# GQA rotary embedding: the half-swap moved from a TensorE permutation matmul to SBUF-to-SBUF DMAs, with new semaphores and a signed sine table

A Trainium2 kernel in raw Bass, reviewed for correctness before it was run.

## The reference

~~~python
import math
import jax, jax.numpy as jnp
from jax import lax
import numpy as np
D_MODEL = 1024
BATCH = 1
SEQ = 512
DEPTH = 2
GRID_W = 64
Q_BLOCK = 128
NORM_EPS = 1e-6
ROPE_THETA = 10000.0
HY_D = 256
HY_ORDER = 2
HY_EMB = 33
HY_BANDS = (HY_EMB - 1) // 2
HY_FILTER_HIDDEN = 64
HY_DECAY_TARGET = 1e-2
HY_FAST_DECAY_PCT = 0.3
HY_SLOW_DECAY_PCT = 1.5
GQA_HEADS = 8
GQA_KV_HEADS = 2
GQA_HEAD_DIM = 64
MLA_HEADS = 4
MLA_Q_RANK = 256
MLA_KV_RANK = 128
MLA_NOPE_DIM = 64
MLA_ROPE_DIM = 32
MLA_V_DIM = 64
D_MIX = HY_D + GQA_HEADS * GQA_HEAD_DIM + MLA_HEADS * MLA_V_DIM
D_FF = 2816
IN_SPLITS = ((HY_ORDER + 1) * HY_D, GQA_HEADS * GQA_HEAD_DIM, GQA_KV_HEADS * GQA_HEAD_DIM,
             GQA_KV_HEADS * GQA_HEAD_DIM, MLA_Q_RANK, MLA_KV_RANK, MLA_ROPE_DIM)
D_IN = 1952
kernel_name = 'hybrid_hyena_gqa_mla_encoder'
F32 = jnp.float32
def rms_norm(x, g):
    xf = x.astype(F32)
    y = xf * lax.rsqrt(jnp.mean(xf * xf, axis=-1, keepdims=True) + NORM_EPS)
    return (y * g.astype(F32)).astype(x.dtype)
def dwconv3(x, w, b):
    xp = jnp.pad(x, ((0, 0), (1, 1), (0, 0)))
    return xp[:, :-2] * w[0] + xp[:, 1:-1] * w[1] + xp[:, 2:] * w[2] + b
def axial_rope_tables(row_idx, col_idx, rot_dim):
    n_axis = rot_dim // 4
    inv = ROPE_THETA ** (-jnp.arange(n_axis, dtype=F32) / n_axis)
    ang = jnp.concatenate([row_idx[:, None].astype(F32) * inv,
                           col_idx[:, None].astype(F32) * inv], axis=-1)
    return jnp.cos(ang), jnp.sin(ang)
def apply_rope(x, cos, sin):
    x1, x2 = jnp.split(x.astype(F32), 2, axis=-1)
    return jnp.concatenate([x1 * cos - x2 * sin, x1 * sin + x2 * cos], axis=-1).astype(x.dtype)
def hyena_position_features(L):
    t = jnp.linspace(0.0, 1.0, L, dtype=F32)[:, None]
    w = 2.0 * math.pi * jnp.arange(L, dtype=F32)[:, None] / L
    f = jnp.linspace(1e-4, HY_BANDS - 1, HY_BANDS, dtype=F32)[None, :]
    z = jnp.concatenate([t, jnp.cos(f * w), -jnp.sin(f * w)], axis=-1)
    max_decay = math.log(HY_DECAY_TARGET) / HY_FAST_DECAY_PCT
    min_decay = math.log(HY_DECAY_TARGET) / HY_SLOW_DECAY_PCT
    deltas = jnp.linspace(min_decay, max_decay, HY_D, dtype=F32)
    window = jnp.exp(-t * jnp.abs(deltas)[None, :])
    return z, window
def hyena_filters(z, window, w1, b1, f1, w2, b2, f2, w3):
    h = jnp.sin(f1.astype(F32) * (z @ w1.astype(F32) + b1.astype(F32)))
    h = jnp.sin(f2.astype(F32) * (h @ w2.astype(F32) + b2.astype(F32)))
    h = (h @ w3.astype(F32)).reshape(-1, HY_ORDER, 2, HY_D)
    return h * window[:, None, None, :]
def bidir_fftconv(u, h_fwd, h_bwd, skip):
    L = u.shape[1]
    k = jnp.concatenate([h_fwd, h_bwd[::-1]], axis=0)
    uf = jnp.fft.rfft(u.astype(F32), n=2 * L, axis=1)
    kf = jnp.fft.rfft(k, axis=0)
    y = jnp.fft.irfft(uf * kf[None], n=2 * L, axis=1)[:, :L]
    return (y + u.astype(F32) * skip.astype(F32)).astype(u.dtype)
def hyena_mixer(u, conv_w, conv_b, filters, skip):
    uc = dwconv3(u, conv_w, conv_b)
    v, x1, x2 = jnp.split(uc, 3, axis=-1)
    z = v
    for i, gate in enumerate((x1, x2)):
        z = gate * bidir_fftconv(z, filters[:, i, 0], filters[:, i, 1], skip[i])
    return z
def gqa_attention(q, k, v, scale):
    B, L, Hq, d = q.shape
    Hkv = k.shape[2]
    G = Hq // Hkv
    nb = L // Q_BLOCK
    qb = q.reshape(B, nb, Q_BLOCK, Hkv, G, d).transpose(1, 0, 3, 4, 2, 5)
    def one_block(qi):
        s = jnp.einsum('bkgqd,bskd->bkgqs', qi, k, preferred_element_type=F32) * scale
        p = jax.nn.softmax(s, axis=-1).astype(v.dtype)
        return jnp.einsum('bkgqs,bskd->bkgqd', p, v)
    o = lax.map(one_block, qb)
    return o.transpose(1, 0, 4, 2, 3, 5).reshape(B, L, Hq * d)
def mla_attention(q_nope, q_pe, k_nope, k_pe, v, scale):
    B, L, H, dn = q_nope.shape
    dr = q_pe.shape[-1]
    dv = v.shape[-1]
    nb = L // Q_BLOCK
    qn = q_nope.reshape(B, nb, Q_BLOCK, H, dn).transpose(1, 0, 3, 2, 4)
    qr = q_pe.reshape(B, nb, Q_BLOCK, H, dr).transpose(1, 0, 3, 2, 4)
    def one_block(args):
        qn_i, qr_i = args
        s = (jnp.einsum('bhqd,bshd->bhqs', qn_i, k_nope, preferred_element_type=F32)
             + jnp.einsum('bhqr,bsr->bhqs', qr_i, k_pe, preferred_element_type=F32)) * scale
        p = jax.nn.softmax(s, axis=-1).astype(v.dtype)
        return jnp.einsum('bhqs,bshd->bhqd', p, v)
    o = lax.map(one_block, (qn, qr))
    return o.transpose(1, 0, 3, 2, 4).reshape(B, L, H * dv)
def setup_inputs(seed: int = 0) -> dict:
    key = jax.random.key(seed)
    ks = jax.random.split(key, 30)
    def nrm(k, shape, scale):
        return jax.random.normal(k, shape, F32) * scale
    def gain(k, n):
        return 1.0 + 0.05 * jax.random.normal(k, (DEPTH, n), F32)
    hy_cols = (HY_ORDER + 1) * HY_D
    return {
        'x': nrm(ks[0], (BATCH, SEQ, D_MODEL), 1.0),
        'mix_pre_norm': gain(ks[1], D_MODEL),
        'w_in': nrm(ks[2], (DEPTH, D_MODEL, D_IN), D_MODEL ** -0.5),
        'hy_conv_w': nrm(ks[3], (DEPTH, 3, hy_cols), 3 ** -0.5),
        'hy_conv_b': nrm(ks[4], (DEPTH, hy_cols), 0.01),
        'hy_filt_w1': nrm(ks[5], (DEPTH, HY_EMB, HY_FILTER_HIDDEN), HY_EMB ** -0.5),
        'hy_filt_b1': nrm(ks[6], (DEPTH, HY_FILTER_HIDDEN), 0.1),
        'hy_filt_freq1': gain(ks[7], HY_FILTER_HIDDEN),
        'hy_filt_w2': nrm(ks[8], (DEPTH, HY_FILTER_HIDDEN, HY_FILTER_HIDDEN), HY_FILTER_HIDDEN ** -0.5),
        'hy_filt_b2': nrm(ks[9], (DEPTH, HY_FILTER_HIDDEN), 0.1),
        'hy_filt_freq2': gain(ks[10], HY_FILTER_HIDDEN),
        'hy_filt_w3': nrm(ks[11], (DEPTH, HY_FILTER_HIDDEN, HY_ORDER * 2 * HY_D), HY_FILTER_HIDDEN ** -0.5),
        'hy_skip': nrm(ks[12], (DEPTH, HY_ORDER, HY_D), 0.5),
        'gqa_q_norm': gain(ks[13], GQA_HEAD_DIM),
        'gqa_k_norm': gain(ks[14], GQA_HEAD_DIM),
        'mla_q_a_norm': gain(ks[15], MLA_Q_RANK),
        'mla_w_uq': nrm(ks[16], (DEPTH, MLA_Q_RANK, MLA_HEADS * (MLA_NOPE_DIM + MLA_ROPE_DIM)), MLA_Q_RANK ** -0.5),
        'mla_kv_a_norm': gain(ks[17], MLA_KV_RANK),
        'mla_w_ukv': nrm(ks[18], (DEPTH, MLA_KV_RANK, MLA_HEADS * (MLA_NOPE_DIM + MLA_V_DIM)), MLA_KV_RANK ** -0.5),
        'hy_out_norm': gain(ks[19], HY_D),
        'gqa_out_norm': gain(ks[20], GQA_HEADS * GQA_HEAD_DIM),
        'mla_out_norm': gain(ks[21], MLA_HEADS * MLA_V_DIM),
        'w_out': nrm(ks[22], (DEPTH, D_MIX, D_MODEL), D_MIX ** -0.5),
        'mix_post_norm': gain(ks[23], D_MODEL),
        'ffn_pre_norm': gain(ks[24], D_MODEL),
        'w_up': nrm(ks[25], (DEPTH, D_MODEL, 2 * D_FF), D_MODEL ** -0.5),
        'ffn_conv_w': nrm(ks[26], (DEPTH, 3, 2 * D_FF), 3 ** -0.5),
        'ffn_conv_b': nrm(ks[27], (DEPTH, 2 * D_FF), 0.01),
        'w_down': nrm(ks[28], (DEPTH, D_FF, D_MODEL), D_FF ** -0.5),
        'ffn_post_norm': gain(ks[29], D_MODEL),
    }
def reference(x, mix_pre_norm, w_in, hy_conv_w, hy_conv_b, hy_filt_w1, hy_filt_b1, hy_filt_freq1,
              hy_filt_w2, hy_filt_b2, hy_filt_freq2, hy_filt_w3, hy_skip, gqa_q_norm, gqa_k_norm,
              mla_q_a_norm, mla_w_uq, mla_kv_a_norm, mla_w_ukv, hy_out_norm, gqa_out_norm,
              mla_out_norm, w_out, mix_post_norm, ffn_pre_norm, w_up, ffn_conv_w, ffn_conv_b,
              w_down, ffn_post_norm):
    B, L, _ = x.shape
    rows = L // GRID_W
    row_idx = jnp.broadcast_to(jnp.arange(rows)[:, None], (rows, GRID_W)).reshape(L)
    col_idx = jnp.broadcast_to(jnp.arange(GRID_W)[None, :], (rows, GRID_W)).reshape(L)
    cos_g, sin_g = axial_rope_tables(row_idx, col_idx, GQA_HEAD_DIM)
    cos_m, sin_m = axial_rope_tables(row_idx, col_idx, MLA_ROPE_DIM)
    z_pos, window = hyena_position_features(L)
    offsets = [int(o) for o in np.cumsum(IN_SPLITS)[:-1]]
    for l in range(DEPTH):
        h = rms_norm(x, mix_pre_norm[l])
        proj = h @ w_in[l]
        hy_in, gq, gk, gv, mq, mkv, mkr = jnp.split(proj, offsets, axis=-1)
        filters = hyena_filters(z_pos, window, hy_filt_w1[l], hy_filt_b1[l], hy_filt_freq1[l],
                                hy_filt_w2[l], hy_filt_b2[l], hy_filt_freq2[l], hy_filt_w3[l])
        y_hy = hyena_mixer(hy_in, hy_conv_w[l], hy_conv_b[l], filters, hy_skip[l])
        q = rms_norm(gq.reshape(B, L, GQA_HEADS, GQA_HEAD_DIM), gqa_q_norm[l])
        k = rms_norm(gk.reshape(B, L, GQA_KV_HEADS, GQA_HEAD_DIM), gqa_k_norm[l])
        q = apply_rope(q, cos_g[:, None, :], sin_g[:, None, :])
        k = apply_rope(k, cos_g[:, None, :], sin_g[:, None, :])
        v = gv.reshape(B, L, GQA_KV_HEADS, GQA_HEAD_DIM)
        y_gqa = gqa_attention(q, k, v, GQA_HEAD_DIM ** -0.5)
        cq = rms_norm(mq, mla_q_a_norm[l])
        qm = (cq @ mla_w_uq[l]).reshape(B, L, MLA_HEADS, MLA_NOPE_DIM + MLA_ROPE_DIM)
        q_nope, q_pe = jnp.split(qm, [MLA_NOPE_DIM], axis=-1)
        q_pe = apply_rope(q_pe, cos_m[:, None, :], sin_m[:, None, :])
        ckv = rms_norm(mkv, mla_kv_a_norm[l])
        kv = (ckv @ mla_w_ukv[l]).reshape(B, L, MLA_HEADS, MLA_NOPE_DIM + MLA_V_DIM)
        k_nope, v_m = jnp.split(kv, [MLA_NOPE_DIM], axis=-1)
        k_pe = apply_rope(mkr, cos_m, sin_m)
        y_mla = mla_attention(q_nope, q_pe, k_nope, k_pe, v_m,
                              (MLA_NOPE_DIM + MLA_ROPE_DIM) ** -0.5)
        groups = jnp.concatenate([rms_norm(y_hy, hy_out_norm[l]),
                                  rms_norm(y_gqa, gqa_out_norm[l]),
                                  rms_norm(y_mla, mla_out_norm[l])], axis=-1)
        x = x + rms_norm(groups @ w_out[l], mix_post_norm[l])
        h = rms_norm(x, ffn_pre_norm[l])
        up = dwconv3(h @ w_up[l], ffn_conv_w[l], ffn_conv_b[l])
        gate, val = jnp.split(up, 2, axis=-1)
        f = (jax.nn.gelu(gate, approximate=True) * val) @ w_down[l]
        x = x + rms_norm(f, ffn_post_norm[l])
    return x
_drawn_inputs = setup_inputs
def setup_inputs(seed=0):
    import zlib
    import numpy as np
    out = dict(_drawn_inputs(seed))
    spreads = {}
    factors = {'ffn_conv_b': 4.513}
    for name, (base, spread) in spreads.items():
        noise = np.random.default_rng([zlib.crc32(name.encode()), seed]).standard_normal(out[name].shape)
        drawn = base * np.exp(spread * noise) if base else spread * noise
        out[name] = __import__('jax').numpy.asarray(drawn.astype(out[name].dtype))
    for name, factor in factors.items():
        out[name] = (out[name] * factor).astype(out[name].dtype)
    return out
~~~

## The kernel before

This version passed the check below.

Parts that the change does not touch are left out, as marked.

~~~python
from contextlib import ExitStack
import concourse.bass as bass
import numpy as np
from concourse import mybir
F32 = mybir.dt.float32
F32R = mybir.dt.float32r
ACT = mybir.ActivationFunctionType
ALU = mybir.AluOpType
AX = mybir.AxisListType
P = 128
DM, T, DEPTH = 1024, 512, 2
DC = DM // P
TC = T // P
GRID_W = 64
EPS = 1e-6
HD, HEMB, HHID = 256, 33, 64
GH, GKV, GD = 8, 2, 64
MH, MQR, MKVR, MN, MR, MV = 4, 256, 128, 64, 32, 64
MD = MN + MR
DFF = 2816
FC = DFF // P
D_IN = 3 * HD + GH * GD + 2 * GKV * GD + MQR + MKVR + MR
NF = T // 2
WIN = -(-D_IN // P)
C_Q = 3 * HD // P
C_K = C_Q + GH * GD // P
C_V = C_K + 1
C_MQ = C_V + 1
C_MKV = C_MQ + MQR // P
C_MKR = C_MKV + 1
assert C_MKR == WIN - 1 and D_IN - C_MKR * P == MR
ITEM = 8
I_OUT = WIN
I_UP = I_OUT + DC
I_DOWN = I_UP + 2 * FC
DOWN_PARTS = [(k, min(ITEM, FC - k)) for k in range(0, FC, ITEM)]
ITEMS = I_DOWN + DC * len(DOWN_PARTS)
assert DEPTH == 2 and DEPTH * HHID == P
assert I_OUT % 2 == 0 and I_UP % 2 == 0 and I_DOWN % 2 == 0 and ITEMS % 2 == 0
PM = {}
# ... lines 41 to 45 left out
PM_A = _at
PM["ffn_w0"], PM["ffn_w1"], PM["ffn_w2"], PM["ffn_b"] = P, P + 2 * FC, 2 * P, 2 * P + 2 * FC
PM_ROWS = [PM_A, 4 * FC, 4 * FC]
PML = 3 * P
MAGIC = 1.5 * 2.0 ** 23
PI2 = (6.28125, 0.0019350051879882812, 3.019916e-07)
PI = 3.1415925
class Chain:
    def __init__(self, eng, sem):
        self.eng, self.sem, self.n = eng, sem, 0
    def do(self, ins):
        ins.then_inc(self.sem, 1)
        self.n += 1
    def join(self):
        self.eng.wait_ge(self.sem, self.n)
def build(nc, a, out):
    ctx = ExitStack()
    with ctx:
        def sb(name, shape, dt=F32, scope=ctx):
            return scope.enter_context(nc.sbuf_tensor(name, shape, dt))
        def sem(name):
            return ctx.enter_context(nc.semaphore(name))
        xT = sb("xT", [P, DC, T])
        raw = sb("raw", [P, 2, ITEM * P])
        wh = sb("wh", [P, 2, ITEM * P], F32R)
        wl = sb("wl", [P, 2, ITEM * P], F32R)
        ident = sb("ident", [P, P])
        ones = sb("ones", [P, P])
        b64 = sb("b64", [P, P])
        perm_g = sb("perm_g", [P, P])
        perm_m = sb("perm_m", [MD, MD])
        rope = sb("rope", [P, 4, T])
        rbc = sb("rbc", [P, T])
        std = sb("std", [P, T])
        rr = sb("rr", [P, 2, T])
        sq = sb("sq", [P, 2, T])
        acc = sb("acc", [P, T])
        yt = sb("yt", [P, 2, T])
        pad = sb("pad", [P, 2, T + 2])
        cv = sb("cv", [P, 2, T])
        pm = sb("pm", [P, DEPTH * PML])
        h2 = sb("h2", [P, T + 4])
# ... lines 88 to 123 left out
        with ExitStack() as s:
            TF = sb("TF", [P, 2, 2, T], F32, s)
            TI = sb("TI", [P, 2, 4, NF], F32, s)
            KP = sb("KP", [P, 2, 2, T], F32, s)
            KM = sb("KM", [P, 2, 2, T], F32, s)
# ... lines 129 to 153 left out
            yh = sb("yh", [P, DC, T], F32R, s)
            yl = sb("yl", [P, DC, T], F32R, s)
            mkf = sb("mkf", [P, MH, T], F32, s)
            mv = sb("mv", [P, TC, 2, 3 * MV], F32, s)
            probT1 = sb("probT1", [P, TC, T], F32, s)
        probT = [probT0, probT1]
        ysave = probT0
        groot = [rbc[:], cv[:, 1, :], rbc[:]]
        ps = ctx.enter_context(nc.psum_tensor("ps", [P, 8, T], F32))
        S = {}
        for name in (
                "ident_in", "fconst_in", "fw2_in", "const_in", "x_in0", "x_in1", "x_in2", "x_in3", "par_in", "w3_in",
                "filt_in", "tab_in", "mla_in", "raw0", "raw1", "out_sem",
                "raw_ok", "const_ok", "x_tr", "x_first", "fst_tr", "par_tr", "par_ok", "f_mm", "f_arg", "f_sin",
                "hi_ready", "lo_ready", "pe_item",
                "x_new", "gh_ready", "gl_ready", "xsq", "xsq_used", "xstat", "rbc_ready",
                "ysq", "ysq_used", "ycopy", "stat_post", "rms_post", "t_ready",
                "evac", "conv1", "conv_done", "nsq", "nstat", "nstd", "nrm", "nperm", "roped", "vtr", "vcopy", "khi", "klo",
                "fc_mm", "fc_done", "fd_mm", "fd_copy", "fd_done",
                "ha_mm", "hu_copy", "he_mm", "ho_mm", "he_copy", "h_prod", "hc_mm", "h_done",
                "q2hi", "q2lo", "s_tile", "nmax", "p_ready", "pt_tile", "pt_act", "pt_dve", "pv", "head_inv", "y_head",
                "mhi", "mlo", "kr_copy", "b7_full", "b7_free",
                "gsq", "gsq_used", "gstat", "gstd", "y_norm", "ygh", "ygl",
                "f_evac", "f_conv1", "f_conv", "f_gelu", "f_prod", "f_hi", "f_lo",
                "o_tr", "o_copy", "dve_self", "act_self"):
            S[name] = sem(name)
        dve_self = S["dve_self"]
        block = ctx.enter_context(nc.Block())
        def one(w, lay):
            return w[bass.ds(lay, 1)]
        SQ_BANKS = [(2, 6), (0, 1)]
        STAT_BANK = [0, 2]
        LAG = 4
        W_BANK = [0, 1, 3] + [(t - 3) % 2 for t in range(3, WIN - 2)] + [4, 5]
        ROOT_BANK = [2] * 6 + [6]
        GROUPS = [(uc, 0, 2, 0), (qf, 0, 4, 2), (cq, 0, 2, 6)]
        B7 = []
        for hh in range(MH):
            B7 += [("q", hh), ("perm", hh), ("k", hh)]
        B7 += [("v", s) for s in range(TC)]
        assert len(B7) == 2 * GH
        HEADS = GH + MH
        @block.sync
        def _(sp):
            tok = a["x"].rearrange("b (c p) d -> p (b c) d", p=P)
            sp.dma_start(ident[:], a["c_ident"]).then_inc(S["ident_in"], 16)
            w_in = a["w_in"].rearrange("l (c p) n -> l p c n", p=P)
            w_out = a["w_out"].rearrange("l (c p) n -> l p c n", p=P)
            w_up = a["w_up"].rearrange("l (c p) n -> l p c n", p=P)
            w_down = a["w_down"].rearrange("l (c p) n -> l p c n", p=P)
            def item(lay, n, src, tiles=ITEM, cols=P):
                slot = item.slot
                item.slot = 1 - slot
                sp.wait_ge(S["lo_ready"], lay * ITEMS + n + 1)
                dst = raw[:, slot, :].rearrange("p (c n) -> p c n", n=P)[:, 0:tiles, 0:cols]
                sp.dma_start(dst, src.rearrange("o p c n -> (o p) c n")).then_inc(S[f"raw{slot}"], 16)
            item.slot = 0
            def x_quarter(i):
                cols = slice(i * DM // 4, (i + 1) * DM // 4)
                sp.dma_start(xio[:, :, cols], tok[:, :, cols]).then_inc(S[f"x_in{i}"], 16)
            x_quarter(0)
            sp.dma_start(zT[:], a["c_z"]).then_inc(S["fconst_in"], 16)
            sp.dma_start(fw1[:], a["hy_filt_w1"].rearrange("l k n -> k l n")).then_inc(S["fconst_in"], 16)
            for i, n in enumerate(("hy_filt_b1", "hy_filt_freq1", "hy_filt_b2", "hy_filt_freq2")):
                sp.dma_start(fst[i:i + 1, :], a[n].rearrange("(o l) n -> o (l n)", o=1)).then_inc(S["fconst_in"], 16)
            x_quarter(1)
            x_quarter(2)
            item(0, 0, w_in[0:1, :, :, 0:P])
            x_quarter(3)
            sp.wait_ge(S["const_ok"], 1)
            for l in range(DEPTH):
                at = slice(l * HHID, (l + 1) * HHID)
                sp.dma_start(fw2[at, at], a["hy_filt_w2"][l]).then_inc(S["fw2_in"], 16)
            stage = pstage[:].rearrange("p (l t) n -> p t l n", t=3)
            g0 = PM["g_out"]
# ... lines 229 to 236 left out
            for row, tile, v in rows:
                sp.dma_start(stage[row:row + v.shape[1] // P, tile, :, :],
                             v.rearrange("l (k p) -> k l p", p=P)).then_inc(S["par_in"], 16)
            for n, m in (("gqa_q_norm", "gq"), ("gqa_k_norm", "gk")):
                for half in range(2):
                    sp.dma_start(stage[PM[m]:PM[m] + 1, 0, :, half * GD:(half + 1) * GD],
                                 a[n].rearrange("(o l) n -> o l n", o=1)).then_inc(S["par_in"], 16)
            item(0, 1, w_in[0:1, :, :, P:2 * P])
            for l in range(DEPTH):
                for lo in range(0, 4 * HD, T):
                    sp.dma_start(w3[l * HHID:(l + 1) * HHID, l, lo:lo + T], a["hy_filt_w3"][l][:, lo:lo + T]
                                 ).then_inc(S["w3_in"], 16)
            for dst, src in ((b64, "c_b64"), (perm_g, "c_perm_g"), (perm_m, "c_perm_m"), (rope, "c_rope")):
                sp.dma_start(dst[:], a[src]).then_inc(S["const_in"], 16)
            sp.wait_ge(S["par_ok"], 3 * DEPTH)
            sp.wait_ge(S["f_sin"], 2)
            for lay in range(DEPTH):
                sp.wait_ge(S["x_new"], lay * 2 * DC + DC)
                sp.dma_start(win[:], a["c_win"]).then_inc(S["filt_in"], 16)
                for i in range(2, 4):
                    item(lay, i, w_in[bass.ds(lay, 1), :, :, i * P:(i + 1) * P])
                sp.dma_start(TF[:], a["c_tf"]).then_inc(S["tab_in"], 16)
                sp.dma_start(TI[:], a["c_ti"]).then_inc(S["tab_in"], 16)
                for i in range(4, WIN - 3, 2):
                    for j in range(2):
                        item(lay, i + j, w_in[bass.ds(lay, 1), :, :, bass.ds((i + j) * P, P)])
                for i in range(WIN - 2, WIN):
                    w = min(P, D_IN - i * P)
                    item(lay, i, w_in[bass.ds(lay, 1), :, :, i * P:i * P + w], cols=w)
                sp.wait_ge(S["h_prod"], lay * 2 + 2)
                sp.dma_start(uqr[:], one(a["mla_w_uq"], lay).rearrange("o (c p) n -> (o p) c n", p=P)).then_inc(S["mla_in"], 16)
                sp.dma_start(ukr[:], one(a["mla_w_ukv"], lay).rearrange("o p n -> (o p) n")).then_inc(S["mla_in"], 16)
                for i in range(2):
                    item(lay, I_OUT + i, w_out[bass.ds(lay, 1), :, :, i * P:(i + 1) * P])
                for i in range(2, DC - 1, 2):
                    for j in range(2):
                        item(lay, I_OUT + i + j, w_out[bass.ds(lay, 1), :, :, bass.ds((i + j) * P, P)])
                for j in range(FC):
                    item(lay, I_UP + 2 * j, w_up[bass.ds(lay, 1), :, :, bass.ds(j * P, P)])
                    item(lay, I_UP + 2 * j + 1, w_up[bass.ds(lay, 1), :, :, bass.ds(DFF + j * P, P)])
                for m in range(0, DC - 1, 2):
                    for j in range(2):
# ... lines 279 to 285 left out
            for c in range(0, DC, 2):
                cols = slice(c * P, (c + 2) * P)
                sp.wait_ge(S["o_copy"], c + 2)
                sp.dma_start(res[:, :, cols], xout[:, :, cols]).then_inc(S["out_sem"], 16)
            sp.wait_ge(S["out_sem"], 16 * (DC // 2))
        @block.gpsimd
        def _(pool):
# ... lines 293 to 343 left out
        def _(act):
            A = nc.scalar.activation
# ... lines 346 to 350 left out
            C = Chain(act, S["act_self"])
            def inverse_root(dst, tmp, src, width, bias=True):
                if bias:
                    C.do(A(tmp, src, ACT.Ln, bias=eps[:, 0:1], scale=1.0 / width))
# ... lines 355 to 382 left out
            def post(lay, b):
                act.wait_ge(S["stat_post"], lay * 2 + b + 1)
                inverse_root(rr[:, 0, :], std[:], ps[:, STAT_BANK[b], :], DM).then_inc(S["rms_post"], 1)
            def sines(k):
                act.wait_ge(S["f_arg"], k + 1)
# ... lines 388 to 406 left out
            for lay in range(DEPTH):
# ... lines 408 to 414 left out
                nsq_n = [0]
                def squares(i, src):
                    act.wait_ge(S["evac"], lay * WIN + i + 1)
                    k = nsq_n[0]
                    nsq_n[0] += 1
                    if k >= 2:
                        act.wait_ge(S["nstat"], lay * 7 + {2: 1, 3: 2, 4: 3, 5: 4, 6: 5, 7: 6}[k])
                    A(sq[:, k % 2, :], src, ACT.Square).then_inc(S["nsq"], 1)
                def root(k, width):
                    if k:
                        act.wait_ge(S["nrm"], lay * 7 + k)
                    act.wait_ge(S["nstat"], lay * 7 + k + 1)
                    inverse_root(rr[:, 0, :], std[:], ps[:, ROOT_BANK[k], :], width).then_inc(S["nstd"], 1)
                def khi():
                    act.wait_ge(S["roped"], lay * 6 + 5)
                    for kv in range(GKV):
                        rows = slice(kv * GD, (kv + 1) * GD)
                        for half in range(2):
                            A(ka[half * GD:(half + 1) * GD, kv, :], cv[rows, 0, :], ACT.Copy).then_inc(S["khi"], 1)
                def q_hi(h):
                    rows = slice((h % 2) * GD, (h % 2 + 1) * GD)
                    if h >= 2:
                        act.wait_ge(S["s_tile"], lay * 4 * HEADS + 4 * (h - 1))
                    A(q2[rows, h % 2, :], qf[rows, h // 2, :], ACT.Copy).then_inc(S["q2hi"], 1)
                def filt_copy(k):
                    act.wait_ge(S["fd_mm"], lay * 8 + 2 * k + 1)
# ... lines 441 to 585 left out
                for j in range(FC):
# ... lines 587 to 596 left out
                    act.wait_ge(S["f_conv"], r * 2 + 1)
                    A(gact[:], cv[:, 0, :], ACT.Gelu_apprx_tanh).then_inc(S["f_gelu"], 1)
                    if j < FC - 1:
                        hi(lay, j * 2 + (I_UP + 5), 1)
# ... lines 601 to 619 left out
        def _(pe):
            mm = nc.tensor.matmul
            def filt_layer(k):
                w, x = (fw1[:].rearrange("k l n -> k (l n)"), zT[:]) if k == 0 else (fw2[:], h1[:])
                mm(ps[:, 6, :], w, x, start=True, stop=True).then_inc(S["f_mm"], 1)
            pe.sem_inc(S["pe_item"], 2)
            pe.wait_ge(S["ident_in"], 16)
# ... lines 627 to 649 left out
            def x_stat(q):
                pe.wait_ge(S["xsq_used"], q * DC + DC)
                mm(ps[:, SQ_BANKS[q % 2][0], :], ones[:], acc[:], start=True, stop=True).then_inc(S["xstat"], 1)
            def stat_post(lay, b):
                pe.wait_ge(S["ysq_used"], (lay * 2 + b + 1) * (DC - 1))
# ... lines 655 to 657 left out
                pe.wait_ge(S["ysq"], (lay * 2 + b + 1) * DC)
                mm(ps[:, bank, :], ones[:], sq[:, (DC - 1) % 2, :], start=False, stop=True).then_inc(S["stat_post"], 1)
            def tiles(lay, n, slot, bank, tile_n, rh, rl, k0, start, stop, cols=P, gate=None, ks=None):
                g = lay * ITEMS + n
                pe.wait_ge(S["hi_ready"], g + 1)
# ... lines 663 to 692 left out
            for lay in range(DEPTH):
# ... lines 694 to 701 left out
                def filt_taps(j):
                    par_, c = divmod(j, 2)
                    if j == 0:
                        pe.wait_ge(S["filt_in"], lay * 16 + 16)
                        pe.wait_ge(S["w3_in"], 16 * 2 * DEPTH)
                    if j >= 2:
# ... lines 708 to 716 left out
                def filt_spec(k):
                    b = 4 + 2 * (k % 2)
                    if k == 0:
                        pe.wait_ge(S["tab_in"], lay * 32 + 32)
                        pe.wait_ge(S["fc_done"], lay * 4 + 4)
                    if k >= 2:
# ... lines 723 to 752 left out
                    pe.wait_ge(S["h_prod"], lay * 2 + o + 1)
                    for cc in range(2):
                        for par_ in range(2):
                            spec = fa if par_ == 0 else fb
                            for k in range(4):
                                ri, fc = divmod(k, 2)
                                lo = fc * HD + cc * P
                                ins = mm(ps[:, 6 + cc, par_ * NF:(par_ + 1) * NF], spec[:, ri, lo:lo + P],
                                         TI[:, par_, k, :], start=(k == 0), stop=(k == 3))
                    ins.then_inc(S["hc_mm"], 1)
                def stat(k, chunks, weights, first_sq):
                    pe.wait_ge(S["nsq"], lay * 8 + first_sq + len(chunks))
                    pe.wait_ge(S["const_in"], 16 * 4)
                    if k:
                        pe.wait_ge(S["nstd"], lay * 7 + k)
                    for n, s_ in enumerate(chunks):
                        ins = mm(ps[:, ROOT_BANK[k], :], weights[:], sq[:, s_, :], start=(n == 0), stop=(n == len(chunks) - 1))
                    ins.then_inc(S["nstat"], 1)
                def permute(k, src):
                    pe.wait_ge(S["nrm"], lay * 7 + k + 1)
                    if k:
                        pe.wait_ge(S["roped"], lay * 6 + k)
                    mm(ps[:, 3, :], perm_g[:], src, start=True, stop=True).then_inc(S["nperm"], 1)
                def scores(h):
                    for qc in range(TC):
                        cols = slice(qc * P, (qc + 1) * P)
                        if h == 0:
                            if qc == 0:
                                pe.wait_ge(S["evac"], lay * WIN + WIN - 2)
                            if qc == 2:
                                pe.wait_ge(S["nstd"], lay * 7 + 6)
                            if qc == 3:
                                pe.wait_ge(S["vcopy"], lay + 1)
                        else:
                            pe.wait_ge(S["p_ready"], (lay * HEADS + h - 1) * 4 + qc + 1)
# ... lines 788 to 804 left out
                for t in range(2, WIN):
# ... lines 806 to 823 left out
                    if t == 2:
                        filt_taps(1)
                    if t == 3:
                        filt_taps(2)
                        filt_taps(3)
                    if t == 4:
                        filt_spec(0)
                        filt_spec(1)
                    if t == 10:
                        h_turn(1)
                    if C_Q <= t - 1 <= C_K:
                        stat(t - 1 - C_Q, [(t - 1 - C_Q) % 2], b64, t - 1 - C_Q)
                    if C_Q <= t - 3 < C_K:
                        permute(t - 3 - C_Q, qf[:, t - 3 - C_Q, :])
                    if t - 3 == C_K:
                        permute(4, cv[:, 0, :])
                    if t == C_V + 3:
                        pe.wait_ge(S["evac"], lay * WIN + C_V + 1)
                        pe.wait_ge(S["roped"], lay * 6 + 5)
                        for s_ in range(TC):
                            ins = nc.tensor.transpose(ps[:, 3, s_ * P:(s_ + 1) * P], cv[:, 1, s_ * P:(s_ + 1) * P], ident[:])
                        ins.then_inc(S["vtr"], 1)
                    if t == C_MQ + 2:
                        stat(5, [1, 0], ones, 5)
                pe.wait_ge(S["h_done"], lay * 2 + 2)
                stat(6, [1], ones, 7)
                pe.wait_ge(S["evac"], lay * WIN + WIN)
                mm(ps[0:MD, 7, :], perm_m[:], kr[0:MD, :], start=True, stop=True).then_inc(S["nperm"], 1)
                def group(g):
                    n = GROUPS[g][2]
# ... lines 854 to 857 left out
                    pe.wait_ge(S["gsq_used"], lay * DC + GROUPS[g][3] + n)
                    mm(ps[:, 7, :], ones[:], acc[:], start=True, stop=True).then_inc(S["gstat"], 1)
                def bank7(k):
                    kind, i = B7[k]
                    if k:
                        pe.wait_ge(S["b7_free"], lay * len(B7) + k)
                    else:
                        pe.wait_ge(S["roped"], lay * 6 + 6)
                        pe.wait_ge(S["mhi"], lay * 4 + 3)
                        pe.wait_ge(S["mlo"], lay * 4 + 3)
# ... lines 868 to 975 left out
        def _(dve):
            V = Chain(dve, dve_self)
            tt, ts, stt = nc.vector.tensor_tensor, nc.vector.tensor_scalar, nc.vector.scalar_tensor_tensor
            copy = nc.vector.tensor_copy
            def operand_lo(q, off, c):
                dve.wait_ge(S["gh_ready"], q * DC + c + 1)
                stt(out=gl[:, c, :], in0=xT[:, c, :], scalar=pm[:, bass.ds(off + c, 1)], in1=gh[:, c, :].bitcast(F32),
                    op0=ALU.mult, op1=ALU.subtract).then_inc(S["gl_ready"], 1)
            def ysum(lay, b, m):
                dve.wait_ge(S["ysq"], (lay * 2 + b) * DC + m + 1)
                if m == 0:
                    copy(acc[:], sq[:, 0, :]).then_inc(S["ysq_used"], 1)
                else:
                    dve.wait_ge(S["ysq_used"], (lay * 2 + b) * (DC - 1) + m)
                    tt(acc[:], acc[:], sq[:, m % 2, :], ALU.add).then_inc(S["ysq_used"], 1)
            def xsum(q):
                for c in range(DC):
                    dve.wait_ge(S["xsq"], q * DC + c + 1)
                    x2 = ps[:, SQ_BANKS[q % 2][c % 2], :]
                    if c == 0:
                        copy(acc[:], x2).then_inc(S["xsq_used"], 1)
                    else:
                        dve.wait_ge(S["xsq_used"], q * DC + c)
                        tt(acc[:], acc[:], x2, ALU.add).then_inc(S["xsq_used"], 1)
            def step(lay, b, gain, c):
                y = ysave[:, c, :] if c < 4 else ps[:, c, :]
                stt(out=tb[:, c, :], in0=y, scalar=pm[:, bass.ds(lay * PML + (gain + c), 1)], in1=rr[:, 0, :],
                    op0=ALU.mult, op1=ALU.mult).then_inc(S["t_ready"], 1)
                if c == 0:
                    dve.wait_ge(S["t_ready"], (lay * 2 + b) * DC + 1)
# ... lines 1006 to 1028 left out
            for lay in range(DEPTH):
                col = lay * PML
                def par(name, i=0, rows=slice(0, P)):
                    return pm[rows, bass.ds(col + (PM[name] + i), 1)]
                def evac(t, dst, rows=P):
                    dve.wait_ge(S["pe_item"], lay * ITEMS + t + 3)
                    if 2 <= t < C_Q:
                        dve.wait_ge(S["conv_done"], lay * 6 + t - 1)
                    tt(dst, ps[0:rows, W_BANK[t], :], rbc[0:rows, :], ALU.mult).then_inc(S["evac"], 1)
                def conv(i):
                    dve.wait_ge(S["conv1"], lay * 6 + i + 1)
# ... lines 1040 to 1044 left out
                def taps(j):
# ... lines 1046 to 1054 left out
                    V.do(tt(hsum[:, j, :], yt[:, 0, :], yt[:, 1, :], ALU.add))
                    tt(hdif[:, j, :], yt[:, 0, :], yt[:, 1, :], ALU.subtract).then_inc(S["fc_done"], 1)
                    V.join()
                def spectrum(k):
# ... lines 1059 to 1064 left out
                    tt(KM[:, ri, :, fc * HD:(fc + 1) * HD], e_, o_, ALU.subtract).then_inc(S["fd_done"], 1)
                def times(x, kk, o, dst):
                    kre = kk[:, 0:1, o, :].to_broadcast([P, 2, T])
                    kim = kk[:, 1:2, o, :].to_broadcast([P, 2, T])
# ... lines 1069 to 1086 left out
                def h_gate(o):
# ... lines 1088 to 1095 left out
                    V.join()
                    tt(uc[:, 1, :], uc[:, 1, :], uc[:, 3 + 2 * o, :], ALU.mult).then_inc(S["h_done"], 1)
                    dve.wait_ge(S["h_done"], lay * 2 + o + 1)
                def norm(k, parts):
                    dve.wait_ge(S["nstd"], lay * 7 + k + 1)
                    for n, (x, g) in enumerate(parts):
                        ins = stt(out=x, in0=x, scalar=g, in1=rr[:, 0, :], op0=ALU.mult, op1=ALU.mult)
                        if n == len(parts) - 1:
                            ins.then_inc(S["nrm"], 1)
                        else:
                            V.do(ins)
                            V.join()
                    dve.wait_ge(S["nrm"], lay * 7 + k + 1)
                def rotate(k, x, rows, table, bank=3):
                    dve.wait_ge(S["nperm"], lay * 6 + k + 1)
                    dve.wait_ge(S["const_in"], 16 * 4)
                    V.do(tt(yt[rows, 0, :], x, rope[rows, table, :], ALU.mult))
                    V.do(tt(yt[rows, 1, :], ps[rows, bank, :], rope[rows, table + 1, :], ALU.mult))
                    V.join()
                    tt(x, yt[rows, 0, :], yt[rows, 1, :], ALU.add).then_inc(S["roped"], 1)
                def klo():
                    for kv in range(GKV):
                        rows = slice(kv * GD, (kv + 1) * GD)
                        for half in range(2):
                            dve.wait_ge(S["khi"], lay * 4 + 2 * kv + 2)
                            tt(kb[half * GD:(half + 1) * GD, kv, :], cv[rows, 0, :], ka[rows, kv, :].bitcast(F32),
                               ALU.subtract).then_inc(S["klo"], 1)
                def mla_lo(k):
                    dst, src, hi_ = ((uql, uqr, uqh), (ukl, ukr, ukh), (cql, cq, cqh), (ckl, ckv, ckh))[k]
                    dve.wait_ge(S["mhi"], lay * 4 + k + 1)
                    tt(dst[:], src[:], hi_[:].bitcast(F32), ALU.subtract).then_inc(S["mlo"], 1)
                def maxima(h):
                    scale = GD ** -0.5 if h < GH else MD ** -0.5
# ... lines 1129 to 1131 left out
                    V.join()
                    ts(ns[:, h % 2, :], nm[:, h % 2, :], -scale, None, ALU.mult).then_inc(S["nmax"], 1)
                everything = slice(0, P)
                if lay == 0:
# ... lines 1136 to 1142 left out
                for t in range(WIN):
# ... lines 1144 to 1179 left out
                        taps(3)
                    if 0 <= t - 1 < C_Q:
                        conv(t - 1)
                    if t == 7:
                        h_second(0)
                    if t == 11:
                        h_second(1)
                    if C_Q <= t - 2 < C_K:
                        norm(t - 2 - C_Q, [(qf[:, t - 2 - C_Q, :], par("gq"))])
                    if t - 2 == C_K:
                        norm(4, [(cv[:, 0, :], par("gk"))])
                    if C_Q <= t - 3 < C_K:
                        rotate(t - 3 - C_Q, qf[:, t - 3 - C_Q, :], everything, 0)
                    if t - 3 == C_K:
                        rotate(4, cv[:, 0, :], everything, 0)
                    if t == C_V + 3:
                        dve.wait_ge(S["vtr"], lay + 1)
                        v = ps[:, 3, :].rearrange("p (s n) -> p s n", s=TC)
                        V.do(copy(vg[:, :, 0:GD], v[:, :, 0:GD]))
                        copy(vg[:, :, 2 * GD:3 * GD], v[:, :, GD:2 * GD]).then_inc(S["vcopy"], 1)
                    if t == 4:
                        spectrum(0)
                        spectrum(1)
                    if t == 6:
                        h_first(0)
                rotate(5, kr[MN:MD, :], slice(MN, MD), 2, bank=7)
                mla_lo(2)
                norm(6, [(ckv[:], par("mkva"))])
                gsq_n = [0]
                def group_sum(g):
                    for c in range(GROUPS[g][2]):
                        k = gsq_n[0]
                        gsq_n[0] += 1
                        dve.wait_ge(S["gsq"], lay * DC + k + 1)
                        if c == 0:
                            if g:
                                dve.wait_ge(S["gstat"], lay * 3 + g)
                            copy(acc[:], sq[:, k % 2, :]).then_inc(S["gsq_used"], 1)
                        else:
                            dve.wait_ge(S["gsq_used"], lay * DC + k)
                            tt(acc[:], acc[:], sq[:, k % 2, :], ALU.add).then_inc(S["gsq_used"], 1)
                def group_norm(g):
                    src, _, n, c0 = GROUPS[g]
                    dve.wait_ge(S["gstd"], lay * 3 + g + 1)
                    for c in range(n):
                        stt(out=src[:, c, :], in0=src[:, c, :], scalar=par("g_out", c0 + c), in1=groot[g], op0=ALU.mult,
                            op1=ALU.mult).then_inc(S["y_norm"], 1)
                def group_lo(g):
                    src, _, n, c0 = GROUPS[g]
                    for c in range(n):
                        dve.wait_ge(S["ygh"], lay * DC + c0 + c + 1)
                        tt(yl[:, c0 + c, :], src[:, c, :], yh[:, c0 + c, :].bitcast(F32), ALU.subtract).then_inc(S["ygl"], 1)
                V.do(nc.vector.memset(mv[:, :, :, MV:2 * MV], 1.0))
                def pt_copy(h, sc):
# ... lines 1234 to 1237 left out
                def bank7(k):
                    kind, i = B7[k]
                    dve.wait_ge(S["b7_full"], lay * len(B7) + k + 1)
                    if kind == "q":
                        copy(mqf[0:MD, i, :], ps[0:MD, 7, :]).then_inc(S["b7_free"], 1)
                        dve.wait_ge(S["b7_free"], lay * len(B7) + k + 1)
                    elif kind == "perm":
                        V.do(tt(yt[0:MD, 0, :], mqf[0:MD, i, :], rope[0:MD, 2, :], ALU.mult))
                        V.do(tt(yt[0:MD, 1, :], ps[0:MD, 7, :], rope[0:MD, 3, :], ALU.mult))
                        V.join()
                        tt(mqf[0:MD, i, :], yt[0:MD, 0, :], yt[0:MD, 1, :], ALU.add).then_inc(S["b7_free"], 1)
                    elif kind == "k":
                        copy(mkf[0:MN, i, :], ps[0:MN, 7, :]).then_inc(S["b7_free"], 1)
                    else:
                        v = ps[:, 7, :].rearrange("p (a b n) -> p a b n", a=2, b=2)
                        V.do(copy(mv[:, i, :, 0:MV], v[:, :, 0, MN:MN + MV]))
                        copy(mv[:, i, :, 2 * MV:3 * MV], v[:, :, 1, MN:MN + MV]).then_inc(S["b7_free"], 1)
                def head_out(h):
                    swapped = (h // 4) % 2 if h < GH else h % 2
# ... lines 1257 to 1261 left out
                    dve.wait_ge(S["head_inv"], lay * HEADS + h + 1)
                    tt(dst, ps[o_rows, 6, :], rr[o_rows, h % 2, :], ALU.mult).then_inc(S["y_head"], 1)
                for h in range(HEADS):
                    if h + 1 < HEADS:
# ... lines 1266 to 1308 left out
                for j in range(FC):
                    r = lay * FC + j
                    def f_evac(k):
                        dve.wait_ge(S["pe_item"], lay * ITEMS + j * 2 + (I_UP + k + 3))
                        tt(pad[:, k, 1:T + 1], ps[:, 2 + 2 * (j % 2) + k, :], rbc[:], ALU.mult).then_inc(S["f_evac"], 1)
                    def f_conv(k):
                        dve.wait_ge(S["f_conv1"], r * 2 + k + 1)
# ... lines 1316 to 1319 left out
                        stt(out=c, in0=pad[:, k, 2:T + 2], scalar=pm[:, bass.ds(col + j + (PM["ffn_w2"] + k * FC), 1)],
                            in1=c, op0=ALU.mult, op1=ALU.add).then_inc(S["f_conv"], 1)
                    f_evac(0)
                    f_evac(1)
# ... lines 1324 to 1328 left out
                    dve.wait_ge(S["f_conv"], r * 2 + 2)
                    tt(fprod[:], gact[:], cv[:, 1, :], ALU.mult).then_inc(S["f_prod"], 1)
                f_low(FC - 1)
                for m in range(DC - 1):
# ... lines 1333 to 1338 left out
                        operand_lo(lay * 2 + 2, col + PML + PM["mix_pre"], c - 2)
                V.join()
def constants():
    c = {}
    c["c_ident"] = np.eye(P, dtype=np.float32)
    c["c_b64"] = np.kron(np.eye(2), np.ones((GD, GD))).astype(np.float32)
    def swap(n, at, total):
        m = np.zeros((total, total), np.float32)
        for i in range(n):
            m[at + n + i, at + i] = -1.0
            m[at + i, at + n + i] = 1.0
        return m
    c["c_perm_g"] = swap(GD // 2, 0, P) + swap(GD // 2, GD, P)
    c["c_perm_m"] = swap(MR // 2, MN, MD)
    rows, cols = np.divmod(np.arange(T), GRID_W)
    def angles(rot):
        n = rot // 4
        inv = (np.float32(10000.0) ** (-np.arange(n, dtype=np.float32) / np.float32(n))).astype(np.float32)
        ang = np.concatenate([rows[:, None].astype(np.float32) * inv, cols[:, None].astype(np.float32) * inv], -1)
        return ang.astype(np.float64)
    rope = np.zeros((P, 4, T), np.float32)
    g, m = angles(GD), angles(MR)
    for i in range(4):
        rope[i * GD // 2:(i + 1) * GD // 2, 0] = np.cos(g).T
        rope[i * GD // 2:(i + 1) * GD // 2, 1] = np.sin(g).T
    rope[:MN, 2] = 1.0
    for i in range(2):
        at = MN + i * MR // 2
        rope[at:at + MR // 2, 2] = np.cos(m).T
        rope[at:at + MR // 2, 3] = np.sin(m).T
    c["c_rope"] = rope
    bands = (HEMB - 1) // 2
    t = np.linspace(0.0, 1.0, T, dtype=np.float32)[:, None]
    w = (np.float32(2.0 * np.pi) * np.arange(T, dtype=np.float32)[:, None] / np.float32(T)).astype(np.float32)
    f = np.linspace(1e-4, bands - 1, bands, dtype=np.float32)[None, :]
    fw = (f * w).astype(np.float32).astype(np.float64)
    c["c_z"] = np.ascontiguousarray(np.concatenate([t, np.cos(fw), -np.sin(fw)], -1).astype(np.float32).T)
# ... lines 1376 to 1393 left out
NAMES = ['x', 'mix_pre_norm', 'w_in', 'hy_conv_w', 'hy_conv_b', 'hy_filt_w1', 'hy_filt_b1', 'hy_filt_freq1',
# ... lines 1395 to 1397 left out
def kernel(**inputs):
# ... lines 1399 to 1403 left out
    aps = {n: nc.dram_tensor(n, v.shape, F32, kind="ExternalInput").ap() for n, v in arrays.items()}
    out = nc.dram_tensor("out", (1, T, DM), F32, kind="ExternalOutput").ap()
# ... lines 1406 to 1409 left out
~~~

## The change

The GQA rotary step needs each 64-wide head with its 32-row halves exchanged. The old code made this on TensorE with `perm_g`, into PSUM bank 3. The new code has the sync engine copy four 32-partition blocks per chunk from the normalised `qf`/`cv` rows into an idle SBUF buffer, alternating `rr[:, 1, :]` and `acc`, and moves the minus sign of the rotation into the sine table. This takes five fp32 matmuls per layer off TensorE and drops one constant.

~~~diff
--- before.py
+++ after.py
@@ -71,9 +71,8 @@
         wl = sb("wl", [P, 2, ITEM * P], F32R)
         ident = sb("ident", [P, P])
         ones = sb("ones", [P, P])
         b64 = sb("b64", [P, P])
-        perm_g = sb("perm_g", [P, P])
         perm_m = sb("perm_m", [MD, MD])
         rope = sb("rope", [P, 4, T])
         rbc = sb("rbc", [P, T])
         std = sb("std", [P, T])
@@ -162,9 +161,9 @@
         ps = ctx.enter_context(nc.psum_tensor("ps", [P, 8, T], F32))
         S = {}
         for name in (
                 "ident_in", "fconst_in", "fw2_in", "const_in", "x_in0", "x_in1", "x_in2", "x_in3", "par_in", "w3_in",
-                "filt_in", "tab_in", "mla_in", "raw0", "raw1", "out_sem",
+                "filt_in", "tab_in", "mla_in", "raw0", "raw1", "sw_in0", "sw_in1", "out_sem",
                 "raw_ok", "const_ok", "x_tr", "x_first", "fst_tr", "par_tr", "par_ok", "f_mm", "f_arg", "f_sin",
                 "hi_ready", "lo_ready", "pe_item",
                 "x_new", "gh_ready", "gl_ready", "xsq", "xsq_used", "xstat", "rbc_ready",
                 "ysq", "ysq_used", "ycopy", "stat_post", "rms_post", "t_ready",
@@ -185,8 +184,9 @@
         STAT_BANK = [0, 2]
         LAG = 4
         W_BANK = [0, 1, 3] + [(t - 3) % 2 for t in range(3, WIN - 2)] + [4, 5]
         ROOT_BANK = [2] * 6 + [6]
+        SWAP = [rr[:, 1, :], acc[:]]
         GROUPS = [(uc, 0, 2, 0), (qf, 0, 4, 2), (cq, 0, 2, 6)]
         B7 = []
         for hh in range(MH):
             B7 += [("q", hh), ("perm", hh), ("k", hh)]
@@ -207,8 +207,18 @@
                 sp.wait_ge(S["lo_ready"], lay * ITEMS + n + 1)
                 dst = raw[:, slot, :].rearrange("p (c n) -> p c n", n=P)[:, 0:tiles, 0:cols]
                 sp.dma_start(dst, src.rearrange("o p c n -> (o p) c n")).then_inc(S[f"raw{slot}"], 16)
             item.slot = 0
+            def swap_halves(lay, k):
+                x = qf[:, k, :] if k < C_K - C_Q else cv[:, 0, :]
+                sp.wait_ge(S["nrm"], lay * 7 + k + 1)
+                if k >= 2:
+                    sp.wait_ge(S["roped"], lay * 6 + k - 1)
+                half = GD // 2
+                for b in range(P // half):
+                    o = b + 1 - 2 * (b % 2)
+                    sp.dma_start(SWAP[k % 2][b * half:(b + 1) * half, :], x[o * half:(o + 1) * half, :]
+                                 ).then_inc(S[f"sw_in{k % 2}"], 16)
             def x_quarter(i):
                 cols = slice(i * DM // 4, (i + 1) * DM // 4)
                 sp.dma_start(xio[:, :, cols], tok[:, :, cols]).then_inc(S[f"x_in{i}"], 16)
             x_quarter(0)
@@ -245,9 +255,9 @@
             for l in range(DEPTH):
                 for lo in range(0, 4 * HD, T):
                     sp.dma_start(w3[l * HHID:(l + 1) * HHID, l, lo:lo + T], a["hy_filt_w3"][l][:, lo:lo + T]
                                  ).then_inc(S["w3_in"], 16)
-            for dst, src in ((b64, "c_b64"), (perm_g, "c_perm_g"), (perm_m, "c_perm_m"), (rope, "c_rope")):
+            for dst, src in ((b64, "c_b64"), (perm_m, "c_perm_m"), (rope, "c_rope")):
                 sp.dma_start(dst[:], a[src]).then_inc(S["const_in"], 16)
             sp.wait_ge(S["par_ok"], 3 * DEPTH)
             sp.wait_ge(S["f_sin"], 2)
             for lay in range(DEPTH):
@@ -259,11 +269,15 @@
                 sp.dma_start(TI[:], a["c_ti"]).then_inc(S["tab_in"], 16)
                 for i in range(4, WIN - 3, 2):
                     for j in range(2):
                         item(lay, i + j, w_in[bass.ds(lay, 1), :, :, bass.ds((i + j) * P, P)])
+                        if i + j >= C_Q + 4:
+                            swap_halves(lay, i + j - C_Q - 4)
                 for i in range(WIN - 2, WIN):
                     w = min(P, D_IN - i * P)
                     item(lay, i, w_in[bass.ds(lay, 1), :, :, i * P:i * P + w], cols=w)
+                    if i == C_K + 4:
+                        swap_halves(lay, 4)
                 sp.wait_ge(S["h_prod"], lay * 2 + 2)
                 sp.dma_start(uqr[:], one(a["mla_w_uq"], lay).rearrange("o (c p) n -> (o p) c n", p=P)).then_inc(S["mla_in"], 16)
                 sp.dma_start(ukr[:], one(a["mla_w_ukv"], lay).rearrange("o p n -> (o p) n")).then_inc(S["mla_in"], 16)
                 for i in range(2):
@@ -761,19 +775,14 @@
                                          TI[:, par_, k, :], start=(k == 0), stop=(k == 3))
                     ins.then_inc(S["hc_mm"], 1)
                 def stat(k, chunks, weights, first_sq):
                     pe.wait_ge(S["nsq"], lay * 8 + first_sq + len(chunks))
-                    pe.wait_ge(S["const_in"], 16 * 4)
+                    pe.wait_ge(S["const_in"], 16 * 3)
                     if k:
                         pe.wait_ge(S["nstd"], lay * 7 + k)
                     for n, s_ in enumerate(chunks):
                         ins = mm(ps[:, ROOT_BANK[k], :], weights[:], sq[:, s_, :], start=(n == 0), stop=(n == len(chunks) - 1))
                     ins.then_inc(S["nstat"], 1)
-                def permute(k, src):
-                    pe.wait_ge(S["nrm"], lay * 7 + k + 1)
-                    if k:
-                        pe.wait_ge(S["roped"], lay * 6 + k)
-                    mm(ps[:, 3, :], perm_g[:], src, start=True, stop=True).then_inc(S["nperm"], 1)
                 def scores(h):
                     for qc in range(TC):
                         cols = slice(qc * P, (qc + 1) * P)
                         if h == 0:
@@ -832,12 +841,8 @@
                     if t == 10:
                         h_turn(1)
                     if C_Q <= t - 1 <= C_K:
                         stat(t - 1 - C_Q, [(t - 1 - C_Q) % 2], b64, t - 1 - C_Q)
-                    if C_Q <= t - 3 < C_K:
-                        permute(t - 3 - C_Q, qf[:, t - 3 - C_Q, :])
-                    if t - 3 == C_K:
-                        permute(4, cv[:, 0, :])
                     if t == C_V + 3:
                         pe.wait_ge(S["evac"], lay * WIN + C_V + 1)
                         pe.wait_ge(S["roped"], lay * 6 + 5)
                         for s_ in range(TC):
@@ -1105,15 +1110,17 @@
                         else:
                             V.do(ins)
                             V.join()
                     dve.wait_ge(S["nrm"], lay * 7 + k + 1)
-                def rotate(k, x, rows, table, bank=3):
-                    dve.wait_ge(S["nperm"], lay * 6 + k + 1)
-                    dve.wait_ge(S["const_in"], 16 * 4)
+                def rotate(k, x, rows, table, other, sem, count):
+                    dve.wait_ge(S[sem], count)
+                    dve.wait_ge(S["const_in"], 16 * 3)
                     V.do(tt(yt[rows, 0, :], x, rope[rows, table, :], ALU.mult))
-                    V.do(tt(yt[rows, 1, :], ps[rows, bank, :], rope[rows, table + 1, :], ALU.mult))
+                    V.do(tt(yt[rows, 1, :], other, rope[rows, table + 1, :], ALU.mult))
                     V.join()
                     tt(x, yt[rows, 0, :], yt[rows, 1, :], ALU.add).then_inc(S["roped"], 1)
+                def rotate_k(k, x):
+                    rotate(k, x, everything, 0, SWAP[k % 2], f"sw_in{k % 2}", (lay * (3 - k % 2) + k // 2 + 1) * 64)
                 def klo():
                     for kv in range(GKV):
                         rows = slice(kv * GD, (kv + 1) * GD)
                         for half in range(2):
@@ -1188,11 +1195,11 @@
                         norm(t - 2 - C_Q, [(qf[:, t - 2 - C_Q, :], par("gq"))])
                     if t - 2 == C_K:
                         norm(4, [(cv[:, 0, :], par("gk"))])
                     if C_Q <= t - 3 < C_K:
-                        rotate(t - 3 - C_Q, qf[:, t - 3 - C_Q, :], everything, 0)
+                        rotate_k(t - 3 - C_Q, qf[:, t - 3 - C_Q, :])
                     if t - 3 == C_K:
-                        rotate(4, cv[:, 0, :], everything, 0)
+                        rotate_k(4, cv[:, 0, :])
                     if t == C_V + 3:
                         dve.wait_ge(S["vtr"], lay + 1)
                         v = ps[:, 3, :].rearrange("p (s n) -> p s n", s=TC)
                         V.do(copy(vg[:, :, 0:GD], v[:, :, 0:GD]))
@@ -1201,9 +1208,9 @@
                         spectrum(0)
                         spectrum(1)
                     if t == 6:
                         h_first(0)
-                rotate(5, kr[MN:MD, :], slice(MN, MD), 2, bank=7)
+                rotate(5, kr[MN:MD, :], slice(MN, MD), 2, ps[MN:MD, 7, :], "nperm", lay + 1)
                 mla_lo(2)
                 norm(6, [(ckv[:], par("mkva"))])
                 gsq_n = [0]
                 def group_sum(g):
@@ -1347,9 +1354,8 @@
         for i in range(n):
             m[at + n + i, at + i] = -1.0
             m[at + i, at + n + i] = 1.0
         return m
-    c["c_perm_g"] = swap(GD // 2, 0, P) + swap(GD // 2, GD, P)
     c["c_perm_m"] = swap(MR // 2, MN, MD)
     rows, cols = np.divmod(np.arange(T), GRID_W)
     def angles(rot):
         n = rot // 4
@@ -1359,9 +1365,9 @@
     rope = np.zeros((P, 4, T), np.float32)
     g, m = angles(GD), angles(MR)
     for i in range(4):
         rope[i * GD // 2:(i + 1) * GD // 2, 0] = np.cos(g).T
-        rope[i * GD // 2:(i + 1) * GD // 2, 1] = np.sin(g).T
+        rope[i * GD // 2:(i + 1) * GD // 2, 1] = np.sin(g).T if i % 2 else -np.sin(g).T
     rope[:MN, 2] = 1.0
     for i in range(2):
         at = MN + i * MR // 2
         rope[at:at + MR // 2, 2] = np.cos(m).T
~~~

## The check

The check is the build for the chip, then a run in the instruction-level simulator with its race detector on. The run must end, and the outputs must be finite and agree with the reference within bounds. The ways it can end:

A. it passes
B. a data race: two accesses to the same memory (SBUF, PSUM or DRAM) that nothing orders, a PSUM bank conflict among them
C. a semaphore race: a wait that different increments can meet, or an increment or clear that is not ordered with a wait and can change what the wait sees
D. deadlock or hang: instructions wait on each other for ever, whether the build finds the cycle, the simulator stops, or the run times out
E. NaN or inf turns up in an output or on the way
F. wrong values: finite, but they differ from the reference by more than the check allows
G. a read of memory that was never written or still holds another tile's data, or an access out of bounds
H. the build refuses the kernel: no space, an operand or instruction that the hardware rules do not allow, or a check of the builder such as low-precision accumulation
I. the chip stops the program with an error

## The review, before the run

Constants: C_Q = 6, C_K = 10, C_V = 11, C_MQ = 12, WIN = 16. Chunks k = 0..3 are `qf`; k = 4 is `cv[:, 0, :]`.

**SP order and deadlock.** `swap_halves(k)` follows item 10+k: k = 0..3 inside the pair loop (items 10 to 13), k = 4 at `i == C_K + 4` = 14. While SP waits on `nrm`, items from 11+k on are held back.
- `norm(k)` runs on DVE at t = 8+k. Its own `evac(8+k)` needs only item 8+k, which is already loaded.
- `stat(k+1)` on PE at t = 8+k waits for `nstd` k+1, before tile 9+k. The two `wh` slots imply that `hi(11+k)` waits for tile 9+k. For k ≤ 3 `root(k)` must therefore already precede `hi(11+k)` in ACT's program, or the old version would have hung.
- For k = 4 this rests on the same regular pattern continuing.
- `rotate(k)` at DVE t = 9+k needs swap k, so item 10+k must be issued. That needs the split of item 8+k and nothing later.
- The doubtful part is the second Hyena order. `h_second(1)` stands before `norm(3)` at t = 11, and `h_first(1)` is not shown. If an ACT copy that they need sat behind an affected `hi`, SP and ACT would wait on each other. With `h_turn(1)` at PE t = 10, the natural place for that copy is early enough.

**Swap buffers.**
- `acc`: `xsum` and `x_stat` finish before `rbc`, hence before every `evac` and `norm`. `group_sum` rewrites it after the t loop on DVE, after `rotate(3)` has joined its read.
- `rr[:, 1, :]`: the visible users are the odd heads' reciprocals, which start after `khi`, hence after `roped` 5. Layer 1's swap 0 comes after `nrm` 8, long after layer 0's `head_out`.
- Reuse: swap k ≥ 2 waits for `roped >= lay*6 + k - 1`, so `rotate(k-2)` has finished. `V.join()` places the read of `other` before the `roped` increment.

**DMA source.** The copy starts after `nrm >= lay*7+k+1`. `rotate(k)` overwrites `x` in place only after all four copies have landed.

**Semaphore counts.** Each swap adds 4 × 16 = 64.
- `sw_in0` takes k = 0, 2, 4: 64, 128, 192, then 256, 320, 384 in layer 1.
- `sw_in1` takes k = 1, 3: 64, 128, then 192, 256.
- `(lay * (3 - k % 2) + k // 2 + 1) * 64` gives exactly these.
- Two swaps of one semaphore are never in flight together, so no partial increments can satisfy a wait. This matters because, per the Trainium skill's DMA page, only the full increments show that the data landed.
- `const_in` now has three DMAs, and both visible waits use 16*3. `nperm` has one increment per layer, and `rotate(5)` waits for `lay + 1`.

**PSUM after removing `permute`.** Bank 3 now goes from tile 2 to the V transpose, which waits for `roped` 5 and so follows `evac(2)`. Bank 2 reuse has its own `nstd` wait. PE loses a throttle: `permute(4)` used to place tile 14 (bank 4) after `norm(4)`, and so after `h_second(1)`. That order must now come from the inverse transform's `h_prod` wait, whose place in the loop is not shown, or from tile 14's own gate, which is not shown. `h_second(1)` at t = 11 suggests that the inverse transform runs before tile 14.

**Numerics and layout.** The old matrix gave `-x[32+i]` in a head's first half and `x[i]` in its second. Block mapping 0↔1, 2↔3 with `-sin` for even i and `+sin` for odd i gives the same. The MLA tables 2 and 3 and `perm_m` are untouched. All 128 rows of the buffer are written.

**Hardware rules.** The copies are fp32 to fp32 with partitions only in dim 0. The DVE inputs in SBUF start at partition 0. `rotate(5)` keeps its PSUM operand on rows 64 to 95. Removing `perm_g` only frees space.

Least trusted place: the blocking `sp.wait_ge(S["nrm"], ...)` inside the weight-load stream, followed by the bank 4 order that `permute` used to supply.

Chances: A 62%, B 12%, C 2%, D 17%, E 1%, F 3%, G 1%, H 1%, I 1%.

Forecast: A.

## The result

The version failed with a data race.

~~~text
RaceCondition: Single-core race (core 0)
WRITE(yt) without proper synchronization with prior op READ(yt) which is DVE instruction #127, but this WRITE is only synchronized with DVE instructions through #126.
Prior Instruction I-9861 : DVE TensorTensor wait:S[dve_self]>=70 out=[dt.float32@qf_set+1536:[[2048, 128], [1, 512]]] in=[dt.float32@yt_set:[[1024, 128], [1, 512]], dt.float32@yt_set+512:[[1024, 128], [1, 512]]] op=AluOpType.add  update:S[roped]++1
Current Instruction I-9866 : DVE TensorTensor wait:S[const_in]>=48 out=[dt.float32@yt_set:[[1024, 128], [1, 512]]] in=[dt.float32@cv_set:[[1024, 128], [1, 512]], dt.float32@rope_set:[[2048, 128], [1, 512]]] op=AluOpType.mult  update:S[dve_self]++1
~~~

## The repair

A later version passed the same check. Against the failing version:

~~~diff
--- before.py
+++ after.py
@@ -1108,18 +1108,20 @@
                         if n == len(parts) - 1:
                             ins.then_inc(S["nrm"], 1)
                         else:
                             V.do(ins)
                             V.join()
                     dve.wait_ge(S["nrm"], lay * 7 + k + 1)
                 def rotate(k, x, rows, table, other, sem, count):
                     dve.wait_ge(S[sem], count)
                     dve.wait_ge(S["const_in"], 16 * 3)
+                    if k:
+                        dve.wait_ge(S["roped"], lay * 6 + k)
                     V.do(tt(yt[rows, 0, :], x, rope[rows, table, :], ALU.mult))
                     V.do(tt(yt[rows, 1, :], other, rope[rows, table + 1, :], ALU.mult))
                     V.join()
                     tt(x, yt[rows, 0, :], yt[rows, 1, :], ALU.add).then_inc(S["roped"], 1)
                 def rotate_k(k, x):
                     rotate(k, x, everything, 0, SWAP[k % 2], f"sw_in{k % 2}", (lay * (3 - k % 2) + k // 2 + 1) * 64)
                 def klo():
                     for kv in range(GKV):
                         rows = slice(kv * GD, (kv + 1) * GD)
~~~

## Why

**The fault.** `rotate` uses `yt` as scratch. Its two products write `yt[rows, 0, :]` and `yt[rows, 1, :]`, and its last line reads both back: `tt(x, yt[rows, 0, :], yt[rows, 1, :], ALU.add).then_inc(S["roped"], 1)`. That read is signalled on `roped` only. `V.join()` waits on `dve_self`, which counts the products but not the final add. The next `rotate` may therefore overwrite `yt` only if some other wait covers the previous add.

**What ordered it before.** The deleted `permute(k)` had `if k: pe.wait_ge(S["roped"], lay * 6 + k)` on PE, ahead of its matmul. `rotate(k)` then waited on `nperm`. The path was the add of `rotate(k-1)`, then `roped`, then the matmul, then `nperm`, then `rotate(k)`. That wait looked like protection for PSUM bank 3, but it also protected `yt`.

**What replaced it.** `swap_halves(lay, k)` waits on `nrm` for chunk k and, for k ≥ 2, on `roped` at `lay * 6 + k - 1`. That value needs only rotates 0 to k-2. One step of distance is right for the two swap buffers, because they alternate. It is one too few for `yt`, which every rotate shares.

**Which pair.** The prior instruction writes `qf_set+1536`, an offset of 3 × 512 in a row of 2048 elements, so it is `qf[:, 3, :]`, the add of `rotate(3)`. The current instruction reads `cv_set` at offset 0 and writes `yt_set`, so it is the first product of `rotate(4)`. With C_Q = 6 and C_K = 10, `rotate(3)` runs at t = 12 and `rotate(4)` at t = 13.

Swap 4 waits for `roped >= lay*6 + 3`, which is met by rotates 0, 1 and 2. It also waits for `norm(4)`, which stands before `rotate(3)` in trip 12. Neither covers the add. The latest DVE wait known to bear on it is the `V.join()` of `rotate(3)` (`dve_self>=70`), which covers the two products. This fits "through #126" with the add as #127.

**Why the earlier pairs were not reported.** For k = 1, 2, 3, trip 9+k runs `norm(k+1)` between the two rotates. It ends with `dve.wait_ge(S["nrm"], lay * 7 + k + 1)` (there with its own chunk number), a wait on a DVE instruction later than the add. The checker counts "through" an instruction number, so that wait covers the add as well. Trip 13 has no such `norm`: t - 2 is 11, past C_K. Whatever the unprinted lines of that trip do, the message shows that they bring no covering wait.

**The repair.** `if k: dve.wait_ge(S["roped"], lay * 6 + k)` puts the lost wait directly on DVE, before either product. Each rotate gives one `roped` increment, six per layer, so the value means that rotates 0 to k-1 of this layer have completed. The wait cannot block for ever, since earlier instructions of the same queue supply the increments. It is real ordering, so it cures the race. Only the k = 4 case is needed to remove the reported pair.

For k = 1 to 3 the wait repeats what `norm` already gave. For k = 5 it repeats what `nperm` gave, because the `perm_m` matmul waits for every `evac` of the layer, and the last of those, in trips 14 and 15 by the loop's pattern, follow `rotate(4)`. The rest of the repair diff is context.

**Not settled.** The message does not print the layer. The same gap exists in both layers by the code. A version with the wait for k = 4 alone was not run.

## On a chip

No harm on a chip is shown. This is a write after a read on one engine, and the Trainium skill's "VectorE: DVE Perf Modes" measures stale data only for a read after a write with no semaphore between; whether the later product could overtake the add's reads rests on nothing shown.

## The review in hindsight

The review traced the swap buffers `acc` and `rr[:, 1, :]` but never listed `yt`, which `rotate` writes and reads on every call. The step that stopped short is "Reuse: swap k ≥ 2 waits for `roped >= lay*6 + k - 1`, so `rotate(k-2)` has finished." The statement is true, and it closes only the swap buffers. Together with the `nrm` wait, which `norm(k)` meets before `rotate(k-1)` runs, it also means that nothing in the swap's chain orders `rotate(k-1)`, and that consequence was not followed up.

Under "PSUM after removing `permute`" the review asked what ordering the deleted matmul had supplied, which is the right question. It answered for banks 2, 3 and 4 only, and did not ask what else the deleted `pe.wait_ge(S["roped"], lay * 6 + k)` protected.

The printed lines were enough to show the gap, though lines of trip 13 that are left out could have held a covering wait. The final add comes after the `V.join()` in `rotate`, so that join does not cover it. The printed part of trip 13 has a rotate and no `norm` to wait on DVE in between.

The counts for `sw_in0`, `sw_in1`, `const_in` and `nperm` were right. The two least trusted places, the `nrm` wait on SP and bank 4, stayed unchanged in the version that passed. B was given 12%.

## What to carry to other kernels

When a cross-engine step is removed, list every buffer that its waits ordered, shared scratch included, and not only the buffer that it wrote. When a replacement uses two alternating buffers and waits one step less, check each single-buffered scratch in the same loop against the weaker count. Program order on one engine did not satisfy the race detector here, so for an instruction that signals a different semaphore from the one a join counts, check which wait covers it before its operands are overwritten. Check the last trips of a staggered loop separately, because a neighbouring stage that supplied a wait by chance may have stopped.
